# A change to a kernel

A Trainium2 kernel in Tile for eight cores. Each change is traced through the code before it is run; then its result is given, and at the end why.

## The inputs

From the reference program:

~~~python
D_MODEL = 1024
BATCH = 1
SEQ = 512
DEPTH = 2
N_MIXERS = 2
N_HEADS = 16
HEAD_DIM = D_MODEL // N_HEADS
ATTN_WIDTH = N_HEADS * HEAD_DIM
Q_BLOCK = 128
POOL_WINDOWS = (2, 4, 8, 16)
N_POOL_GROUPS = len(POOL_WINDOWS)
POOL_GROUP_DIM = D_MODEL // N_POOL_GROUPS
D_FF = ((8 * D_MODEL // 3 + 255) // 256) * 256
N_ATTN_LAYERS = (DEPTH + 1) // 2
N_POOL_LAYERS = DEPTH // 2
EPS = 1e-6
kernel_name = "stickbreak_pool_interleaved_trunk"
_drawn_inputs = setup_float32
def setup_float32(seed: int = 0) -> dict:
    key = jax.random.key(0)
    ks = jax.random.split(key, 12)
    f32 = jnp.float32
    x = jax.random.normal(ks[0], (BATCH, SEQ, D_MODEL), f32)
    mix_norm = 1.0 + 0.02 * jax.random.normal(ks[1], (DEPTH, D_MODEL), f32)
    ffn_norm = 1.0 + 0.02 * jax.random.normal(ks[2], (DEPTH, D_MODEL), f32)
    attn_w_qkv = jax.random.normal(ks[3], (N_ATTN_LAYERS, D_MODEL, 3 * ATTN_WIDTH), f32) * D_MODEL ** -0.5
    attn_q_norm = 1.0 + 0.02 * jax.random.normal(ks[4], (N_ATTN_LAYERS, HEAD_DIM), f32)
    attn_k_norm = 1.0 + 0.02 * jax.random.normal(ks[5], (N_ATTN_LAYERS, HEAD_DIM), f32)
    attn_w_o = jax.random.normal(ks[6], (N_ATTN_LAYERS, ATTN_WIDTH, D_MODEL), f32) * ATTN_WIDTH ** -0.5
    pool_w = jax.random.normal(ks[7], (N_POOL_LAYERS, N_POOL_GROUPS, POOL_GROUP_DIM, POOL_GROUP_DIM), f32) * POOL_GROUP_DIM ** -0.5
    pool_scale = 1.0 + 0.02 * jax.random.normal(ks[8], (N_POOL_LAYERS, D_MODEL), f32)
    ffn_w_gu = jax.random.normal(ks[9], (DEPTH, D_MODEL, 2 * D_FF), f32) * D_MODEL ** -0.5
    ffn_w_down = jax.random.normal(ks[10], (DEPTH, D_FF, D_MODEL), f32) * D_FF ** -0.5
    return {"x": x, "mix_norm": mix_norm, "ffn_norm": ffn_norm,
            "attn_w_qkv": attn_w_qkv, "attn_q_norm": attn_q_norm, "attn_k_norm": attn_k_norm,
            "attn_w_o": attn_w_o, "pool_w": pool_w, "pool_scale": pool_scale,
            "ffn_w_gu": ffn_w_gu, "ffn_w_down": ffn_w_down}
def setup_float32(seed=0):
    import zlib
    import numpy as np
    out = dict(_drawn_inputs(seed))
    spreads = {}
    factors = {'mix_norm': 2.856,
     'ffn_norm': 3.239,
     'attn_q_norm': 8.0,
     'attn_k_norm': 8.0,
     'pool_scale': 5.133}
    for name, (base, spread) in spreads.items():
        noise = np.random.default_rng([zlib.crc32(name.encode()), seed]).standard_normal(out[name].shape)
        drawn = base * np.exp(spread * noise) if base else spread * noise
        out[name] = __import__('jax').numpy.asarray(drawn.astype(out[name].dtype))
    for name, factor in factors.items():
        out[name] = (out[name] * factor).astype(out[name].dtype)
    return out
def setup_inputs():
    return {k: jnp.asarray(v).astype(jnp.bfloat16) for k, v in setup_float32(0).items()}
~~~

## The kernel

This version passes the check below.

~~~python
import numpy as np
import ml_dtypes
from concourse import mybir, bass
BF = mybir.dt.bfloat16
F16 = mybir.dt.float16
F32 = mybir.dt.float32
ALU = mybir.AluOpType
AF = mybir.ActivationFunctionType
GROUPS = [list(range(8))]
P = 128
D = 1024
S = 512
NC_ = 8
H = 2
T = S // H
OWN = T // NC_
HALO = 16
NB = OWN // 16
PW = OWN + HALO
FF = 2816
FC = FF // NC_
FT = [(0, 128), (128, 128), (256, 96)]
EPS = 1e-6
I32 = mybir.dt.int32
RSQRT_MAGIC = 0x5F3759DF
RS_LEAD = -5.0 / 16.0
WINDOWS = (2, 4, 8, 16)
PIECES = [(i, i + 256) for i in range(0, D, 256)]
def input_shard_spec():
    core = ("core_a", "core_b", "hbm")
    return {
        "attn_w_o": (None, core, None),
        "ffn_w_down": (None, core, None),
    }
def _bf_consts():
    ident = np.eye(128, dtype=np.float32)
    k = np.arange(128)
    upper = (k[:, None] > k[None, :]).astype(np.float32)
    block = ((k[:, None] // 64) == (k[None, :] // 64)).astype(np.float32) / 64.0
    masks = [(k[:, None] < (64 * h + np.arange(64))[None, :]).astype(np.float32) for h in range(2)]
    sel = (k[:, None] % 16 == np.arange(16)[None, :]).astype(np.float32)
    return np.concatenate([ident, upper, block, *masks, sel], axis=1)
def _late_consts():
    k = np.arange(128)
    mod32 = (k[:, None] % 32 == np.arange(32)[None, :]).astype(np.float32)
    sels = []
    for b in range(2):
        m = np.zeros((128, 128), np.float32)
        m[:, 16 * b:16 * b + 16] = k[:, None] % 16 == np.arange(16)[None, :]
        sels.append(m)
    return np.concatenate([mod32, *sels], axis=1)
def _core_tables():
    out = np.zeros((NC_, 4, OWN, H, 2, 4, PW), np.float32)
    for c in range(NC_):
        for h in range(H):
            k = h * T + c * OWN + np.arange(OWN)
            t = h * T + c * OWN + np.arange(PW)
            for i in range(8):
                w = WINDOWS[i // 2]
                d = t[None, :] - k[:, None]
                m = ((d >= 0) & (d < w)) / np.minimum(t + 1, w)[None, :] - (d == 0)
                out[c, i % 4, :, h, i // 4, i % 4] = RS_LEAD * m
    return out.reshape(NC_ * 4 * OWN, -1)
def kernel(tc, ins, outs):
    nc = tc.nc
    x = ins["x"]
    cst_np = _bf_consts()
    W = cst_np.shape[1]
    cst_d = nc.inline_tensor(cst_np.astype(ml_dtypes.bfloat16), name="cst_bf")
    tab_np = _core_tables()
    TW = tab_np.shape[1]
    tab_d = nc.inline_tensor(tab_np.astype(ml_dtypes.bfloat16), name="core_tab")
    cst2_np = _late_consts()
    cst2_d = nc.inline_tensor(cst2_np.astype(ml_dtypes.bfloat16), name="cst2_bf")
    ENG = mybir.EngineType
    with (
        tc.sbuf_pool(name="sb", bufs=1) as sb,
        tc.sbuf_pool(name="wk", bufs=2) as wk,
        tc.psum_pool(name="ps", bufs=1) as ps,
        tc.manual_schedule(engines={ENG.PE, ENG.Activation, ENG.DVE}),
    ):
        x_sb = wk.tile([P, 4, D], BF, name="x_sb", tag="big")
        def load_x(eng, b):
            eng.dma_start(out=x_sb[:, b, :], in_=x[0, b * 128:(b + 1) * 128, :])
        wraw = wk.tile([P, 8, 384], BF, name="wraw", tag="big")
        wqkv = sb.tile([P, 8, 384], F16, name="wqkv")
        wsrc = ins["attn_w_qkv"][0].rearrange("(c p) e -> p c e", p=P)
        def load_w(i):
            nc.sync.dma_start(out=wraw[:, :, i * 128:(i + 1) * 128], in_=wsrc[:, :, bass.ds(pid * 128 + i * 1024, 128)])
        cst = sb.tile([P, W], BF, name="cst")
        nc.scalar.dma_start(out=cst[:, 0:128], in_=cst_d[:, 0:128])
        load_x(nc.sync, 0)
        load_x(nc.scalar, 1)
        pid = nc.sync.partition_id()
        load_w(1)
        load_x(nc.sync, 2)
        load_x(nc.sync, 3)
        load_w(0)
        nc.sync.dma_start(out=cst[:, 128:W], in_=cst_d[:, 128:W])
        load_w(2)
        ident = cst[:, 0:128]
        upper = cst[:, 128:256]
        blk64 = cst[:, 256:384]
        msk = [cst[:, 384 + 64 * h:448 + 64 * h] for h in range(2)]
        sel = cst[:, 512:528]
        prm = sb.tile([44, P], BF, name="prm")
        mixn = sb.tile([16, P], BF, name="mixn")
        nc.scalar.dma_start(out=mixn[:], in_=ins["mix_norm"][:, :].rearrange("l (c p) -> (l c) p", p=P))
        for r, name in ((32, "attn_q_norm"), (33, "attn_k_norm")):
            nc.gpsimd.dma_start(out=prm[r:r + 1, :].rearrange("o (i d) -> o i d", i=2), in_=ins[name][:, :].unsqueeze(1).broadcast_to([1, 2, 64]))
        nc.gpsimd.dma_start(out=prm[16:32, :], in_=ins["ffn_norm"][:, :].rearrange("l (c p) -> (l c) p", p=P))
        nc.gpsimd.memset(prm[0:16, :], 0.0)
        nc.scalar.preload_act_table_set("natural_log_exp_and_others")
        xres = [sb.tile([P, D], BF, name=f"xres{h}") for h in range(H)]
        for h in range(H):
            nc.gpsimd.memset(xres[h][:], 0.0)
        wo = sb.tile([P, D], BF, name="wo")
        nc.sync.dma_start(out=wo[:], in_=ins["attn_w_o"][0])
        for h in range(H):
            nc.sync.dma_start(out=xres[h][0:OWN, :], in_=x[0, bass.ds(pid * OWN + h * T, OWN), :])
        wgu = [sb.tile([P, 8, 2 * FC], BF, name=f"wgu{l}") for l in range(2)]
        wdn = [sb.tile([P, 3, D], BF, name=f"wdn{l}") for l in range(2)]
        wp_raw = wk.tile([P, 8, 256], BF, name="wp_raw", tag="big")
        wp = sb.tile([P, 8, 256], F16, name="wp")
        psc = sb.tile([P, D], BF, name="psc")
        def ffn_pieces(l):
            src = ins["ffn_w_gu"][l].rearrange("(c p) f -> p c f", p=P)
            res = []
            for g in range(2):
                for q in range(2):
                    res.append((wgu[l][:, 4 * q:4 * q + 4, g * FC:(g + 1) * FC], src[:, 4 * q:4 * q + 4, bass.ds(pid * FC + g * FF, FC)]))
            res.append((wdn[l][:, 0:2, :], ins["ffn_w_down"][l, 0:256, :].rearrange("(k p) d -> p k d", p=P)))
            res.append((wdn[l][0:96, 2, :], ins["ffn_w_down"][l, 256:352, :]))
            return res
        for o, i_ in ffn_pieces(0):
            nc.sync.dma_start(out=o, in_=i_)
        nc.sync.dma_start(out=wp_raw[:], in_=ins["pool_w"][0].rearrange("g (k p) e -> p (g k) e", p=P))
        nc.sync.dma_start(out=psc[:], in_=ins["pool_scale"][:, :].broadcast_to([P, D]))
        tab = sb.tile([P, TW], BF, name="tab")
        nc.sync.dma_start(out=tab[:], in_=tab_d[bass.ds(pid * P, P), :])
        cst2 = sb.tile([P, 288], BF, name="cst2")
        nc.sync.dma_start(out=cst2[:], in_=cst2_d[:, :])
        mod32 = cst2[:, 0:32]
        sel128 = [cst2[:, 32 + 128 * b:160 + 128 * b] for b in range(2)]
        later = ffn_pieces(1)
        def load_later(inst):
            o, i_ = later.pop(0)
            dma = nc.sync.dma_start(out=o, in_=i_)
            tc.add_manual_dep(dma.ins, inst.ins.name, mybir.DependencyInfo(mybir.DependencyClass.Sync, mybir.DependencyReason.DATA), reason="keep the queues free")
        ones = sb.tile([P, S], BF, name="ones")
        nc.vector.memset(ones[:], 1.0)
        oned = sb.tile([P, P], BF, name="oned")
        nc.vector.memset(oned[:], 1.0 / D)
        eps_hi = float(np.float32(EPS / P).astype(ml_dtypes.bfloat16))
        eps_lo = float(np.float32(EPS / P - eps_hi).astype(ml_dtypes.bfloat16))
        epst = [sb.tile([P, P], BF, name=f"epst{i}") for i in range(2)]
        for t, v in zip(epst, (eps_hi, eps_lo)):
            nc.vector.memset(t[:], v)
        xr_bank = [ps.tile([P, 512], F32, name=f"xr{h}") for h in range(H)]
        xr = [t[:, 0:8 * OWN].rearrange("p (c t) -> p c t", c=8) for t in xr_bank]
        def keep_clock(n, start=False):
            for i in range(2 * n):
                nc.tensor.matmul(xr_bank[1][:, 256:512], lhsT=ones[:, 0:128], rhs=ones[:, 0:256], start=start and i == 0, stop=True, skip_group_check=True)
        keep_clock(5, True)
        def rsqrt_act(out, in_, bias=0.0):
            nc.scalar.activation(out, in_, AF.Ln, bias=bias)
            return nc.scalar.activation(out, out, AF.Exp, scale=-0.5)
        ss = sb.tile([P, 4], F32, name="ss")
        xT = sb.tile([P, 8, S], BF, name="xT")
        def square(b):
            junk = wk.tile([P, D], BF, name="junk", bufs=1)
            nc.scalar.activation(junk[:], x_sb[:, b, :], AF.Square, accum_out=ss[:, b:b + 1])
        def turn(b):
            t_ps = ps.tile([P, 8, P], BF, name="t_ps", tag="mm", bufs=6)
            for c in range(8):
                nc.tensor.transpose(t_ps[:, c, :], x_sb[:, b, c * 128:(c + 1) * 128], ident)
            dst = xT[:, :, b * 128:(b + 1) * 128]
            nc.vector.tensor_copy(dst, t_ps[:])
        for b in range(2):
            square(b)
            turn(b)
        prm_ps = ps.tile([P, 64], BF, name="prm_ps", tag="mm", bufs=6)
        nc.tensor.transpose(prm_ps[:, 0:16], mixn[:], ident[0:16, 0:16])
        prc = sb.tile([P, 34], F32, name="prc")
        nc.vector.tensor_copy(prc[:, 0:16], prm_ps[:, 0:16])
        pid_t = nc.tensor.partition_id()
        gmix = [prc[:, 8 * l:8 * l + 8] for l in range(2)]
        gsc = sb.tile([P, 32], F32, name="gsc")
        gmix1s = gsc[:, 8:16]
        gffns = [gsc[:, 16 + 8 * l:24 + 8 * l] for l in range(2)]
        qg = prc[:, 32:33]
        kg = sb.tile([P, 2], F32, name="kg")
        nc.vector.memset(kg[:], 0.0)
        def scale_act(i, chunks):
            for c in chunks:
                cs = slice(i * 128, (i + 1) * 128)
                nc.scalar.activation(wqkv[:, c, cs], wraw[:, c, cs], AF.Copy, scale=gmix[0][:, c:c + 1])
        def scale_w(eng, i, chunks=range(8)):
            for c in chunks:
                cs = slice(i * 128, (i + 1) * 128)
                eng.tensor_scalar(wqkv[:, c, cs], wraw[:, c, cs], gmix[0][:, c:c + 1], None, op0=ALU.mult)
        ms = sb.tile([P, 4], F32, name="ms")
        rx = sb.tile([P, 4], F32, name="rx")
        epsb = sb.tile([P, 4, P], BF, name="epsb")
        qT = [sb.tile([P, 4, 64], F16, name=f"qT{h}") for h in range(H)]
        kT = [sb.tile([P, S], F16, name=f"kT{hd}") for hd in range(2)]
        sqk = wk.tile([P, S], BF, name="sqk", bufs=1)
        sqq = [wk.tile([P, T], BF, name="sqq") for h in range(H)]
        rk = wk.tile([P, S], F32, name="rk", bufs=1)
        rq = [wk.tile([P, T], F32, name="rq") for h in range(H)]
        pk = ps.tile([P, S], F32, name="pk", tag="mm", bufs=6)
        pqa = ps.tile([P, T], F32, name="pqa", tag="mm", bufs=6)
        pq = [pqa[:], xr_bank[1][:, 0:T]]
        xTh = xT.rearrange("p c (b h q) -> p c b h q", b=4, h=2)
        def proj_k(lo, hi, cs=range(8)):
            for c in cs:
                nc.tensor.matmul(pk[:, lo:hi], lhsT=wqkv[:, c, 128:256], rhs=xT[:, c, lo:hi], start=c == 0 and lo == 0, stop=c == 7, skip_group_check=True)
        def proj_q(h, cs):
            for c in cs:
                nc.tensor.matmul(pq[h], lhsT=wqkv[:, c, 0:128], rhs=xTh[:, c, :, h, :], start=c == 0, stop=c == 7, skip_group_check=True)
        def mean_eps(pm, w, o):
            for b in range(4):
                nc.tensor.matmul(pm[:, b * w:(b + 1) * w], lhsT=epsb[:, b, :], rhs=ident[:, o:o + w], start=b == 0, stop=False, skip_group_check=True)
        def mean_sq(pm, sq):
            nc.tensor.matmul(pm[:], lhsT=blk64, rhs=sq[:], start=False, stop=True, skip_group_check=True)
        scale_w(nc.vector, 1, range(0, 5))
        scale_act(1, range(5, 8))
        keep_clock(2)
        turn(2)
        square(2)
        proj_k(0, 256, range(0, 4))
        turn(3)
        square(3)
        proj_k(0, 256, range(4, 8))
        proj_k(256, 384)
        nc.tensor.transpose(prm_ps[:, 16:50], prm[0:34, :], ident[0:34, 0:34])
        proj_k(384, 512)
        nc.vector.tensor_copy(prc[:, 16:34], prm_ps[:, 32:50])
        nc.vector.tensor_scalar(ms[:], ss[:], 1.0 / D, EPS, op0=ALU.mult, op1=ALU.add)
        for hd in range(2):
            r = slice(64 * hd, 64 * hd + 64)
            nc.vector.tensor_scalar(kg[r, hd:hd + 1], prc[r, 33:34], 0.125, None, op0=ALU.mult)
        nc.vector.tensor_scalar(epsb[:], ms[:].unsqueeze(2).broadcast_to([P, 4, P]), EPS, None, op0=ALU.mult)
        scale_w(nc.vector, 0, range(3, 8))
        scale_act(0, range(3))
        nc.scalar.activation(sqk[:], pk[:], AF.Square)
        rsqrt_act(rx[:], ms[:])
        scale_w(nc.gpsimd, 2)
        nc.gpsimd.tensor_scalar(gsc[:], prc[:, 0:32], RS_LEAD, None, op0=ALU.mult)
        pmk = ps.tile([P, S], F32, name="pmk", tag="mm", bufs=6)
        proj_q(0, range(0, 3))
        mean_eps(pmk, P, 0)
        mean_sq(pmk, sqk)
        proj_q(0, range(3, 8))
        nc.scalar.activation(rk[:], pmk[:], AF.Ln)
        nc.scalar.activation(sqq[0][:], pq[0], AF.Square)
        nc.scalar.activation(rk[:], rk[:], AF.Exp, scale=-0.5)
        pmq = ps.tile([P, T], F32, name="pmq", tag="mm", bufs=6)
        mean_eps(pmq, 64, 0)
        proj_q(1, range(0, 4))
        mean_sq(pmq, sqq[0])
        proj_q(1, range(4, 8))
        rsqrt_act(rq[0][:], pmq[:])
        nc.scalar.preload_act_table_set("softplus")
        def put_q(h):
            nc.vector.scalar_tensor_tensor(qT[h].rearrange("p b q -> p (b q)"), pq[h], qg, rq[h][:], op0=ALU.mult, op1=ALU.mult)
        def put_k(hd):
            nc.vector.scalar_tensor_tensor(kT[hd][:], pk[:], kg[:, hd:hd + 1], rk[:], op0=ALU.mult, op1=ALU.mult)
        put_k(0)
        put_q(0)
        put_k(1)
        raw = sb.tile([P, T], F32, name="qraw")
        nc.vector.tensor_copy(raw[:], pq[1])
        pq[1] = raw[:]
        def q_b():
            pmq = ps.tile([P, T], F32, name="pmq", tag="mm", bufs=6)
            mean_eps(pmq, 64, 64)
            mean_sq(pmq, sqq[1])
            return pmq
        def proj_v():
            pv = ps.tile([P, 4, 128], F32, name="pv", tag="mm", bufs=6)
            for b in range(4):
                for c in range(8):
                    nc.tensor.matmul(pv[:, b, :], lhsT=xT[:, c, b * 128:(b + 1) * 128], rhs=wqkv[:, c, 256:384],
                                     start=b == 0 and c == 0, stop=b == 3 and c == 7, skip_group_check=True)
            return pv
        v_sb = sb.tile([P, 4, 128], BF, name="v_sb")
        def evac_v(pv):
            for b in range(4):
                nc.vector.tensor_scalar(v_sb[:, b, :], pv[:, b, :], rx[:, b:b + 1], None, op0=ALU.mult)
        recv = [[sb.tile([P, NB, D], BF, name=f"recv{e}{h}") for h in range(H)] for e in range(3)]
        hall = [[sb.tile([P, NB, NC_, 16, 8], BF, name=f"hall{e}{h}") for h in range(H)] for e in range(2)]
        rall = [[sb.tile([P, NC_, 16, NB], F32, name=f"rall{e}{h}") for h in range(H)] for e in range(2)]
        pall = [sb.tile([P, 1 + NC_, 8, HALO], BF, name=f"pall{h}") for h in range(H)]
        nc.vector.memset(pall[0][:, 0], 0.0)
        oall = [sb.tile([P, 8, 256], BF, name="oall0"), sb.tile([P, 2, D], BF, name="oall1")]
        shared = [t[:] for e in recv for t in e] + [t[:] for e in hall + rall for t in e] + [t[:] for t in oall] + [t[:, 1:] for t in pall]
        with tc.collective(replica_groups=GROUPS, shared_outs=shared, sems=23 * H) as cc:
            sem = iter(cc.sems)
            def exchange(out, in_, **kw):
                s = next(sem)
                inc = cc.remote_dma_broadcast_einops(out, in_, remote_sem=s, **kw)
                cc.wait_inc(s, inc, acquire=[out])
            clock = [0.0]
            arrival = {}
            def scatter(e, h, b, src, lo=0, hi=D):
                exchange(recv[e][h][:, b, lo:hi], src[:, lo:hi], rearrange="R (S j) c -> S (R j) c", sizes=dict(S=8))
                arrival[e, h, b] = clock[0] + 2.2 + 0.55 * (hi - lo) / D
            def evac(i, out, in_):
                if i % 2 == 0:
                    nc.vector.tensor_copy(out, in_)
                else:
                    nc.scalar.activation(out, in_, AF.Copy)
            def block_cols(t, k, rows, b):
                return t[0:rows, k, 128 * b:128 * b + 128]
            OFF = [0, 256, 448, 576]
            NQ = [256, 192, 128, 64]
            def mask(t, h):
                for o, st in ((0, 256), (448, 128)):
                    v = t[:, o:o + 64 + st].rearrange("p (i q) -> p i q", q=64)[:, ::st // 64, :]
                    nc.vector.tensor_tensor(v, v, msk[h].unsqueeze(1).broadcast_to([P, 2, 64]), op=ALU.mult)
            class Att:
                pass
            def att_z(h):
                t = Att()
                t.a = wk.tile([P, 2, 640], BF, name="a_sb")
                t.sp = wk.tile([P, 2, 640], BF, name="sp")
                t.z = []
                for hd in range(2):
                    z0 = ps.tile([P, 448], F32, name="z0", tag="mm", bufs=6)
                    z1 = ps.tile([P, 192], F32, name="z1", tag="mm", bufs=6)
                    t.z.append((z0[:], z1[:]))
                    for i in range(4):
                        zt, o = (z0, OFF[i]) if i < 2 else (z1, OFF[i] - 448)
                        nc.tensor.matmul(zt[:, o:o + NQ[i]], lhsT=kT[hd][:, i * 128:(i + 1) * 128], rhs=qT[h][:, i:4, :],
                                         start=i % 2 == 0, stop=i % 2 == 1, skip_group_check=True)
                return t
            def att_sp(t, h, hd, masked=True):
                for zt, o, w in ((t.z[hd][0], 0, 448), (t.z[hd][1], 448, 192)):
                    nc.scalar.activation(t.sp[:, hd, o:o + w], zt, AF.Softplus)
                if masked:
                    mask(t.sp[:, hd], h)
            def att_spn(t, hd):
                for zt in t.z[hd]:
                    nc.scalar.activation(zt, zt, AF.Softplus, scale=-1.0)
            def exp_table():
                nc.scalar.preload_act_table_set("natural_log_exp_and_others")
            def att_tail(t, hd):
                for i in range(4):
                    zt, o = (t.z[hd][0], OFF[i]) if i < 2 else (t.z[hd][1], OFF[i] - 448)
                    nc.tensor.matmul(zt[:, o:o + NQ[i]], lhsT=upper, rhs=t.sp[:, hd, OFF[i]:OFF[i] + NQ[i]],
                                     start=False, stop=i == 3, skip_group_check=True)
                    for k in range(i + 1, 4):
                        nc.tensor.matmul(zt[:, o + NQ[i] - NQ[k]:o + NQ[i]], lhsT=ones[:, 0:128], rhs=t.sp[:, hd, OFF[k]:OFF[k] + NQ[k]],
                                         start=False, stop=k == 3, skip_group_check=True)
            def att_exp(t, h, hd):
                nc.scalar.activation(t.a[:, hd, 0:448], t.z[hd][0], AF.Exp, scale=-1.0)
                nc.scalar.activation(t.a[:, hd, 448:640], t.z[hd][1], AF.Exp, scale=-1.0)
                mask(t.a[:, hd], h)
            def att_av(t, h):
                po = ps.tile([P, 256], F32, name="po", tag="mm", bufs=6)
                for hd in range(2):
                    for i in range(4):
                        nc.tensor.matmul(po[64 * hd:64 * hd + 64, 256 - NQ[i]:256], lhsT=v_sb[:, i, 64 * hd:64 * hd + 64],
                                         rhs=t.a[:, hd, OFF[i]:OFF[i] + NQ[i]], start=i == 0, stop=i == 3, skip_group_check=True)
                ot = sb.tile([P, 1, T], BF, name=f"oT{h}")
                pov = po.rearrange("p (k s b j) -> p b s j k", k=4, s=8, b=2)
                for b in range(NB):
                    dst = block_cols(ot, 0, P, b).rearrange("p (s j k) -> p s j k", s=8, j=4)
                    nc.vector.tensor_copy(dst, pov[:, b])
                return ot
            def attn_out(h, ot, b, engs, split=False):
                part = wk.tile([P, D], BF, name="part", bufs=4)
                for c in range(2):
                    cs = slice(c * 512, (c + 1) * 512)
                    pd = ps.tile([P, 512], F32, name="pd", tag="mm", bufs=6)
                    nc.tensor.matmul(pd[:], lhsT=block_cols(ot, 0, P, b), rhs=wo[:, cs], start=True, stop=True)
                    evac(engs[c], part[:, cs], pd[:])
                    if split:
                        scatter(0, h, b, part, cs.start, cs.stop)
                if not split:
                    scatter(0, h, b, part)
            def start_residual(h):
                for c in range(8):
                    nc.tensor.matmul(xr[h][:, c, :], lhsT=xres[h][:, c * 128:(c + 1) * 128], rhs=ident[:, 0:OWN],
                                     start=c == 0, stop=False, skip_group_check=True)
            def fold(e, h, b):
                for c in range(8):
                    nc.tensor.matmul(xr[h][:, c, 16 * b:16 * b + 16], lhsT=recv[e][h][:, b, c * 128:(c + 1) * 128], rhs=sel,
                                     start=False, stop=False, skip_group_check=True)
            def mean_square(h, sq, w, slot):
                pm = xr_bank[h][:, 8 * OWN + slot:8 * OWN + slot + w]
                for t in epst:
                    nc.tensor.matmul(pm, lhsT=t[:], rhs=ones[:, 0:w], start=False, stop=False, skip_group_check=True)
                for c in range(8):
                    nc.tensor.matmul(pm, lhsT=oned[:], rhs=sq[:, c, :].rearrange("p (b j) -> p j b", b=NB), start=False, stop=c == 7, skip_group_check=True)
                return pm
            def rsqrt_dve(y, pm, fill=()):
                rows, w = y.shape
                t, e_ = (wk.tile([rows, w], F32, name=f"{n}{w}") for n in ("t", "e"))
                fill = list(fill)
                steps = [
                    lambda: nc.vector.tensor_scalar(y[:].bitcast(I32), pm.bitcast(I32), -0.5, RSQRT_MAGIC, op0=ALU.mult, op1=ALU.add),
                ]
                if w == 1:
                    steps.append(lambda: nc.vector.tensor_scalar(e_[:], y[:], y[:], pm, op0=ALU.mult, op1=ALU.mult))
                else:
                    steps.append(lambda: nc.vector.tensor_tensor(t[:], y[:], y[:], op=ALU.mult))
                    steps.append(lambda: nc.vector.tensor_tensor(e_[:], t[:], pm, op=ALU.mult))
                steps += [
                    lambda: nc.vector.scalar_tensor_tensor(t[:], e_[:], -4.2, e_[:], op0=ALU.add, op1=ALU.mult),
                    lambda: nc.vector.scalar_tensor_tensor(t[:], t[:], 7.0, e_[:], op0=ALU.add, op1=ALU.mult),
                    lambda: nc.vector.scalar_tensor_tensor(y[:], t[:], -7.0, y[:], op0=ALU.add, op1=ALU.mult),
                ]
                for f in steps:
                    f()
                    g = fill.pop(0) if fill else None
                    if g:
                        g()
            def gather(e, h, b):
                xg = sb.tile([P, 16, 8], BF, name=f"xg{e}{h}{b}")
                nc.vector.tensor_tensor(xg.rearrange("p j c -> p c j"), xr[h][:, :, 16 * b:16 * b + 16], gffns[e].unsqueeze(2).broadcast_to([P, 8, 16]), op=ALU.mult)
                exchange(hall[e][h][:, b].rearrange("p s j c -> p s (j c)"), xg.rearrange("p j c -> p (j c)"), repeat="R p t -> S p R t")
            def squares(h):
                sq = wk.tile([P, 8, OWN], BF, name="sq")
                nc.scalar.activation(sq[:], xr[h][:], AF.Square)
                return sq
            def gather_rms(e, h, sq):
                pm = mean_square(h, sq, OWN, e * OWN)
                r = sb.tile([P, OWN], F32, name=f"rms{e}{h}")
                rsqrt_dve(r, pm)
                clock[0] += 0.2
                yield clock[0] + 1.5
                exchange(rall[e][h].rearrange("p s j b -> p s (j b)"), r[:], repeat="R p t -> S p R t")
            def ffn(l, h, then):
                act = sb.tile([P, 3, T], BF, name=f"act{l}{h}")
                hv = hall[l][h].rearrange("p b s j c -> p b c (s j)")
                rv = rall[l][h].rearrange("p s j b -> p (s j) b")
                rt = rv.rearrange("p t b -> p b t")
                late = []
                inst = [None]
                def gate_up(dst, m, g, b, start, stop):
                    f0, fn = FT[m]
                    for c in range(8):
                        inst[0] = nc.tensor.matmul(dst[0:fn], lhsT=wgu[l][:, c, g * FC + f0:g * FC + f0 + fn], rhs=hv[:, b, c],
                                                   start=start and c == 0, stop=stop and c == 7, skip_group_check=True)
                        if c % 4 == 3:
                            yield 0.265
                            run_late()
                def load(unit):
                    for _ in range({(0, 1): (0, 1, 2, 2), (1, 0): (3, 5)}.get((l, h), ()).count(unit)):
                        load_later(inst[0])
                def gate(src, fn):
                    gr = wk.tile([P, NB, P], F32, name="gr")
                    si = wk.tile([P, T], BF, name="si")
                    nc.vector.tensor_tensor(gr[0:fn], src[0:fn], rt[0:fn], op=ALU.mult)
                    nc.scalar.activation(si[0:fn], gr[0:fn].rearrange("p b t -> p (b t)"), AF.Silu)
                    return si
                def up(src, fn):
                    ur = wk.tile([P, NB, P], BF, name="ur")
                    nc.vector.tensor_tensor(ur[0:fn], src[0:fn], rt[0:fn], op=ALU.mult)
                    return ur
                def product(m, si, ur):
                    fn = FT[m][1]
                    nc.vector.tensor_tensor(act[0:fn, m, :], si[0:fn], ur[0:fn].rearrange("p b t -> p (b t)"), op=ALU.mult)
                def run_late(force=False):
                    for e in late:
                        e[0] -= 1
                    while late and (force or late[0][0] <= 0):
                        late.pop(0)[1]()
                order = (0, 1) if l == 0 else (1, 0)
                f0, fn = FT[2]
                w3 = wgu[l].rearrange("p c (g f) -> p c g f", g=2)[:, :, :, f0:f0 + fn]
                pg = ps.tile([P, 2, NB, P], F32, name="pg", tag="mm", bufs=6)
                pg = [pg[:, 0], pg[:, 1]]
                if l == 1:
                    pg1 = [ps.tile([P, NB, P], F32, name="pg1", tag="mm", bufs=6) for _ in range(2)]
                pt = None
                def narrow(b):
                    nonlocal pt
                    if pt is None:
                        pt = ps.tile([P, NB, 2, fn], F32, name="pt", tag="mm", bufs=6)
                    for c in range(8):
                        inst[0] = nc.tensor.matmul(pt[:, b], lhsT=hv[:, b, c], rhs=w3[:, c], start=b == order[0] and c == 0, stop=c == 7, skip_group_check=True)
                        if c % 2:
                            yield 0.2
                            run_late()
                first, last = order
                def finish0():
                    res = [(gate, up)[g](pg[g], FT[0][1]) for g in range(2)]
                    late.append([4, lambda: product(0, *res)])
                if l == 1:
                    for m, p_ in ((0, pg), (1, pg1)):
                        for g in range(2):
                            yield from gate_up(p_[g][:, first], m, g, first, m == 1 or g == 0, False)
                            load(2 * m + g)
                else:
                    for i, b in enumerate(order):
                        for g in range(2):
                            yield from gate_up(pg[g][:, b], 0, g, b, i == 0 and g == 0, i == 1)
                            load(2 * i + g)
                    finish0()
                for i, b in enumerate(order):
                    yield from narrow(b)
                    load(4 + i)
                rc = wk.tile([P, NB], F32, name="rc")
                for b in range(NB):
                    jk = wk.tile([P, P], BF, name="jk", bufs=1)
                    nc.vector.scalar_tensor_tensor(jk[:], rv[:, :, b], 1.0, ident, op0=ALU.mult, op1=ALU.mult, accum_out=rc[:, b:b + 1])
                st = wk.tile([P, NB, fn], BF, name="st")
                pr = wk.tile([P, NB, fn], BF, name="pr")
                for b in range(NB):
                    nc.scalar.activation(st[:, b], pt[:, b, 0], AF.Silu, scale=rc[:, b:b + 1])
                for b in range(NB):
                    nc.vector.scalar_tensor_tensor(pr[:, b], pt[:, b, 1], rc[:, b:b + 1], st[:, b], op0=ALU.mult, op1=ALU.mult)
                def turn_product():
                    pa = ps.tile([P, NB, P], BF, name="pa", tag="mm", bufs=6)
                    for b in range(NB):
                        nc.tensor.transpose(pa[0:fn, b, :], pr[:, b], ident)
                    nc.vector.tensor_copy(act[0:fn, 2, :], pa[0:fn].rearrange("p b t -> p (b t)"))
                late.append([6, turn_product])
                if l == 1:
                    for g in range(2):
                        yield from gate_up(pg[g][:, last], 0, g, last, False, g == 1)
                        load(6 + g)
                    finish0()
                else:
                    pg1 = [ps.tile([P, NB, P], F32, name="pg1", tag="mm", bufs=6) for _ in range(2)]
                res = []
                for g in range(2):
                    for b in order:
                        if l == 0 or b == last:
                            yield from gate_up(pg1[g][:, b], 1, g, b, l == 0 and b == first, b == last)
                    load(8 + g)
                    res.append((gate, up)[g](pg1[g], FT[1][1]))
                run_late(True)
                product(1, *res)
                def down(pd, b, lo, hi, ms_):
                    for m in ms_:
                        fn = FT[m][1]
                        nc.tensor.matmul(pd[:, 0:hi - lo], lhsT=block_cols(act, m, fn, b), rhs=wdn[l][0:fn, m, lo:hi], start=m == 0, stop=m == 1)
                    return 0.263 * len(ms_) * (hi - lo) / 512
                def new_pd():
                    return ps.tile([P, 512], F32, name="pd", tag="mm", bufs=6)
                halves_c = ((0, 512), (512, 1024))
                if l == 0 or h == 0:
                    for b in range(NB):
                        part = wk.tile([P, D], BF, name="part", bufs=4)
                        pds = [new_pd(), new_pd()]
                        last = b == NB - 1
                        if not last:
                            for m in (0, 2):
                                for (lo, hi), pd in zip(halves_c, pds):
                                    yield down(pd, b, lo, hi, (m,))
                        for (lo, hi), pd in zip(halves_c, pds):
                            yield down(pd, b, lo, hi, (0, 2, 1) if last else (1,))
                            evac(1, part[:, lo:hi], pd[:])
                            if last:
                                scatter(l + 1, h, b, part, lo, hi)
                        if not last:
                            scatter(l + 1, h, b, part)
                            arrival[l + 1, h, b] += 0.45
                        if b == 0:
                            launch(then)
                else:
                    launch(then)
                    pds = {}
                    for ps_, ms_ in (((0, 1), (0,)), ((0, 1), (2,)), ((0,), (1,)), ((1,), (1,)), ((2,), (0, 2, 1)), ((3,), (0, 2, 1))):
                        for i in ps_:
                            lo, hi = PIECES[i]
                            for b in range(NB):
                                if ms_[0] == 0:
                                    pds[i, b] = new_pd()
                                yield down(pds[i, b], b, lo, hi, ms_)
                                if ms_[-1] == 1:
                                    part = wk.tile([P, 256], BF, name="parth", bufs=8)
                                    evac(b + 1, part[:], pds[i, b][:, 0:hi - lo])
                                    exchange(recv[2][h][:, b, lo:hi], part[:], rearrange="R (S j) c -> S (R j) c", sizes=dict(S=8))
                                    arrival[2, h, b, i] = clock[0] + 2.2
            def after_attention(h):
                for b in range(NB):
                    yield arrival[0, h, b]
                    fold(0, h, b)
                    clock[0] += 0.2
                    yield clock[0] + 0.25
                    gather(0, h, b)
                sq = squares(h)
                yield clock[0] + 1.1
                yield from gather_rms(0, h, sq)
            x3b = sb.tile([P, 8, P], BF, name="x3b")
            nc.gpsimd.memset(x3b[:], 0.0)
            def pool_layer(h):
                sq = wk.tile([P, 8, OWN], BF, name="sqp")
                xg = wk.tile([P, 8, OWN], BF, name="xgp")
                for b in range(NB):
                    yield arrival[1, h, b]
                    fold(1, h, b)
                    clock[0] += 0.2
                nc.vector.tensor_tensor(xg[:], xr[h][:], gmix[1].unsqueeze(2).broadcast_to([P, 8, OWN]), op=ALU.mult)
                nc.scalar.activation(sq[:], xr[h][:], AF.Square)
                yield clock[0] + 1.0
                pm = xr_bank[1 - h][:, 10 * OWN:11 * OWN]
                for t in epst:
                    nc.tensor.matmul(pm, lhsT=t[:], rhs=ones[:, 0:OWN], start=False, stop=False, skip_group_check=True)
                for c in range(8):
                    nc.tensor.matmul(pm, lhsT=oned[:], rhs=sq[:, c, :], start=False, stop=c == 7, skip_group_check=True)
                xt = wk.tile([P, 2, P], BF, name="xt")
                xt_ps = ps.tile([P, 2, P], BF, name="xt_ps", tag="mm", bufs=6)
                for k in range(2):
                    nc.tensor.transpose(xt_ps[:, k, :], xg[:, 4 * k:4 * k + 4, :].rearrange("p c t -> p (c t)"), ident)
                nc.scalar.copy(xt[:], xt_ps[:])
                r = wk.tile([P, OWN], F32, name="rp")
                rsqrt_dve(r, pm)
                jr = wk.tile([P, OWN], BF, name="jr")
                rt = wk.tile([P, 1], F32, name="rt")
                nc.vector.scalar_tensor_tensor(jr[:], r[:], 1.0, mod32, op0=ALU.mult, op1=ALU.mult, accum_out=rt[:])
                mix = wk.tile([P, 2, 4 * PW], BF, name="mix")
                nc.vector.tensor_scalar(mix.rearrange("p k t -> p (k t)"), tab[:, h * 8 * PW:(h + 1) * 8 * PW], rt[:], None, op0=ALU.mult)
                clock[0] += 0.4
                yield clock[0] + 2.1
                pp_ps = ps.tile([P, 8, PW], F32, name="pp_ps", tag="mm", bufs=6)
                for k in range(2):
                    nc.tensor.matmul(pp_ps[:, 4 * k:4 * k + 4, :].rearrange("p c t -> p (c t)"), lhsT=xt[:, k, :], rhs=mix[:, k, :], start=k == 0, stop=k == 1, skip_group_check=True)
                pn = sb.tile([P, 8, HALO], BF, name=f"pn{h}")
                nc.scalar.copy(pn[:], pp_ps[:, :, OWN:])
                exchange(pall[h][:, 1:], pn[:], repeat="R p c t -> S p R c t")
                pp = wk.tile([P, 8, OWN], BF, name="pp")
                nc.scalar.copy(pp[:], pp_ps[:, :, 0:OWN])
                clock[0] += 0.3
                come = clock[0] + 2.8
                yield clock[0] + 0.85
                def project(out, src):
                    for g in range(4):
                        for ec in range(2):
                            for k in range(2):
                                nc.tensor.matmul(out[:, 2 * g + ec], lhsT=wp[:, 2 * g + k, ec * 128:(ec + 1) * 128], rhs=src(2 * g + k),
                                                 start=False, stop=False, skip_group_check=True)
                project(xr[h], lambda c: pp[:, c, :])
                clock[0] += 0.35
                yield clock[0] + 0.2
                gather(1, h, 1)
                yield come
                if h + 1 < H:
                    nc.gpsimd.tensor_copy(pall[h + 1][:, 0], pall[h][:, NC_])
                project(xr[h][:, :, 0:HALO], lambda c: pall[h][:, bass.ds(pid_t, 1), c, :])
                clock[0] += 0.35
                yield clock[0] + 0.2
                gather(1, h, 0)
                sq = squares(h)
                yield clock[0] + 1.1
                yield from gather_rms(1, h, sq)
                if h == H - 1:
                    nc.vector.tensor_copy(x3b[:, :, 0:OWN], xr[h][:])
            def finish_rows():
                for b in range(NB):
                    while (2, 0, b) not in arrival:
                        yield clock[0] + 0.2
                    yield arrival[2, 0, b]
                    fold(2, 0, b)
                    clock[0] += 0.2
                xo = wk.tile([P, 2, 4, OWN], BF, name="xo")
                nc.scalar.copy(xo[:], xr[0].rearrange("p (g k) t -> p k g t", k=2))
                yield clock[0] + 0.75
                ot = sb.tile([P, 2, P], BF, name="ofin0")
                pf = ps.tile([P, 2, P], BF, name="pf", tag="mm", bufs=6)
                for k in range(2):
                    nc.tensor.transpose(pf[:, k, :], xo[:, k].rearrange("p g t -> p (g t)"), ident)
                nc.scalar.copy(ot[:], pf[:])
                clock[0] += 0.15
                exchange(oall[0][:], ot.rearrange("p k d -> p (k d)"), repeat="R p f -> S p R f")
                dst = outs[0][0, 0:T, :].rearrange("(r t) (g f) -> g t r f", r=8, g=4)
                for g in range(4):
                    nc.sync.dma_start(out=dst[g], in_=oall[0][32 * g:32 * g + 32])
            def finish(h):
                yield clock[0] + 1.0
                ot = sb.tile([OWN, D], BF, name=f"ofin{h}")
                pf = xr_bank
                for c in range(8):
                    nc.tensor.matmul(pf[c // 4][:, c % 4 * 128:c % 4 * 128 + 128], lhsT=x3b[:, c, :], rhs=ident, start=c % 4 == 0, stop=False, skip_group_check=True)
                clock[0] += 0.5
                dst = outs[0][0, h * T:(h + 1) * T, :].rearrange("(p b) c -> p b c", b=2)
                for i, (lo, hi) in enumerate(PIECES):
                    src = pf[lo // 512][:, lo % 512:lo % 512 + hi - lo]
                    for b in range(2):
                        while (2, h, b, i) not in arrival:
                            yield clock[0] + 0.2
                        yield arrival[2, h, b, i]
                        nc.tensor.matmul(src, lhsT=sel128[b], rhs=recv[2][h][:, b, lo:hi], start=False, stop=b == 1, skip_group_check=True)
                        clock[0] += 0.26 * (hi - lo) / 512
                    evac(i, ot[:, lo:hi], src[0:OWN])
                    exchange(oall[h][:, :, lo:hi], ot[:, lo:hi], repeat="R (j b) c -> S (R j) b c", sizes=dict(b=2))
                    eng = nc.scalar if i == len(PIECES) - 1 else nc.sync
                    eng.dma_start(out=dst[:, :, lo:hi], in_=oall[h][:, :, lo:hi])
                yield clock[0]
            def out_b(t1):
                yield clock[0]
                att_tail(t1, 1)
                clock[0] += 0.5
                for hd in range(2):
                    att_exp(t1, 1, hd)
                nc.scalar.preload_act_table_set("silu_and_others")
                yield clock[0] + 2.2
                ot = att_av(t1, 1)
                clock[0] += 0.3
                yield clock[0] + 0.9
                start_residual(1)
                for b in range(NB):
                    attn_out(1, ot, b, (0, 1))
                    clock[0] += 0.5
                    yield clock[0] + 0.2
                yield from after_attention(1)
                for k in range(2):
                    nc.vector.tensor_tensor(wp.rearrange("p (g k) e -> p g k e", k=2)[:, :, k, :], wp_raw.rearrange("p (g k) e -> p g k e", k=2)[:, :, k, :],
                                            psc.rearrange("p (g e) -> p g e", g=4), op=ALU.mult)
            chains = []
            def step(ch):
                if not isinstance(ch, list):
                    ch = next(c for c in chains if c[1] is ch)
                clock[0] = max(clock[0], ch[0])
                try:
                    ch[0] = next(ch[1])
                except StopIteration:
                    chains.remove(ch)
            def poll():
                while any(ch[0] <= clock[0] for ch in chains):
                    step(min((ch for ch in chains if ch[0] <= clock[0]), key=lambda ch: ch[0]))
            def launch(gen):
                chains.append([clock[0], gen])
            def drain(gen):
                while any(ch[1] is gen for ch in chains):
                    step(min(chains, key=lambda c: c[0]))
            def run(l, h, then):
                for dur in ffn(l, h, then):
                    clock[0] += dur
                    poll()
            t0 = att_z(0)
            pv = proj_v()
            for hd in range(2):
                att_sp(t0, 0, hd)
                att_spn(t0, hd)
                if hd == 0:
                    nc.vector.tensor_tensor(sqq[1][:], raw[:], raw[:], op=ALU.mult)
            evac_v(pv)
            for hd in range(2):
                att_tail(t0, hd)
            pmq = q_b()
            start_residual(0)
            exp_table()
            for hd in range(2):
                att_exp(t0, 0, hd)
            rsqrt_act(rq[1][:], pmq[:])
            keep_clock(3)
            ot0 = att_av(t0, 0)
            keep_clock(1)
            clock[0] = 100.0
            for b in range(NB):
                attn_out(0, ot0, b, (0, 1), True)
                clock[0] += 0.5
            put_q(1)
            nc.scalar.preload_act_table_set("softplus")
            t1 = att_z(1)
            keep_clock(1)
            chA = after_attention(0)
            launch(chA)
            step(chA)
            att_sp(t1, 1, 0, masked=False)
            att_spn(t1, 0)
            step(chA)
            step(chA)
            step(chA)
            step(chA)
            mask(t1.sp[:, 0], 1)
            att_sp(t1, 1, 1)
            att_tail(t1, 0)
            step(chA)
            step(chA)
            att_spn(t1, 1)
            exp_table()
            keep_clock(1)
            chB = out_b(t1)
            launch(chB)
            pA, pB = pool_layer(0), pool_layer(1)
            run(0, 0, pA)
            drain(chB)
            run(0, 1, pB)
            drain(pA)
            run(1, 0, finish_rows())
            drain(pB)
            run(1, 1, finish(1))
            while chains:
                step(min(chains, key=lambda c: c[0]))
~~~

## The check

Each version is built for the chip and then run in the instruction-level simulator with its race detector on. The run must end, and the outputs must be finite and agree with the reference within bounds. A version can fail by a data race, a semaphore race, a deadlock, NaN or inf, wrong values, a read of memory that it has not written, or a refusal by the build. The simulator fills memory that was never written with NaN and refuses most reads of bytes that still belong to an earlier tile. Tile gives a tile its slot at its first write; tiles of one tag take their slots in the order in which the code first writes them, while other ready work may be reordered; a deadlock over slots is found when the kernel is built.

## Change 1, to the kernel above

~~~diff
--- before.py
+++ after.py
@@ -506,7 +506,7 @@
                 rc = wk.tile([P, NB], F32, name="rc")
                 for b in range(NB):
                     jk = wk.tile([P, P], BF, name="jk", bufs=1)
-                    nc.vector.scalar_tensor_tensor(jk[:], rv[:, :, b], 1.0, ident, op0=ALU.mult, op1=ALU.mult, accum_out=rc[:, b:b + 1])
+                    nc.gpsimd.scalar_tensor_tensor(jk[:], rv[:, :, b], 1.0, ident, op0=ALU.mult, op1=ALU.mult, accum_out=rc[:, b:b + 1])
                 st = wk.tile([P, NB, fn], BF, name="st")
                 pr = wk.tile([P, NB, fn], BF, name="pr")
                 for b in range(NB):
~~~

### Trace

1. The diff has one hunk, in `ffn`. The line that extracts the per-row rms factor moves from `nc.vector.scalar_tensor_tensor` to `nc.gpsimd.scalar_tensor_tensor`. It writes `jk` (tag "jk", bufs=1, [128,128] BF16) and, through `accum_out`, `rc[:, b:b + 1]` (tag "rc", F32, bufs=2). It reads `rv[:, :, b]` (a view of `rall[l][h]`, F32) and `ident` (`cst[:, 0:128]`, BF16). No shape, tag, or index changes.

2. Memory of the operands. `rall` is `sb.tile([P, NC_, 16, NB], F32)`, `ident` sits in `cst`, and `jk` and `rc` come from `wk`; all four are SBUF. The Trainium skill's PSUM page bars GpSimd from PSUM, and none of these is PSUM. Both tensor inputs start at partition 0. The memory rule closes.

3. Shapes. `rall[p, s, j, b]` becomes `rv` as `p (s j) b`, 8*16 = 128 elements at fixed b, with a step of 2 elements. `rv[:, :, 0]` is [128,128] and `rv[:, :, 1]` starts one F32 later, at a 4-byte multiple. `ident` and `jk` are [128,128]. Element alignment holds for both trips, b=0 and b=1.

4. Is the operation itself legal on GpSimd? The line is a three-operand form: (in0 * 1.0) * in1, with a reduction along the free dimension into `accum_out`. Elsewhere the kernel gives `nc.gpsimd` only `memset`, `tensor_scalar` without an accumulator, `tensor_copy` and DMA. Every other `scalar_tensor_tensor` and every other `accum_out` is on `nc.vector` or `nc.scalar`: `put_q`, `put_k`, `rsqrt_dve`, `pr`, `jr`, and `square`. So the passing code gives no instance of this form on the Pool engine.

5. What is known of the accumulator. The Trainium skill's VectorE page says an operation that also writes out its accumulator is two instructions, the main one and an accumulator read; the scalar-operand page places that accumulator in the DVE datapath, among its per-slice resources. ScalarE has its own accumulator output. The GPSIMD page lists memset, tensor_copy, DMA, iota, tensor_tensor and cross-partition work, with no accumulator output. The skill does not state in words that GpSimd refuses `accum_out`, so a refusal is inferred from the accumulator being a feature of the other two engines.

6. If the operation were accepted, is ordering covered? `nc.gpsimd` is outside `tc.manual_schedule(engines={ENG.PE, ENG.Activation, ENG.DVE})`, so Tile may order Pool instructions itself. Dependencies still come from tile accesses. `rall[l][h]` is filled by `exchange`, whose `cc.wait_inc(s, inc, acquire=[out])` names the rall view; a Pool reader is a tracked accessor after that acquire. In the run `ffn(0,0)` the `rall[0][0]` bytes are acquired by the `gather_rms` call reached through `chA`, stepped before `run(0, 0, pA)`.

7. Slots and races. `jk` has one slot; b=1 writes it after b=0 on the same queue, and the tile release covers the write-after-write. `rc` is read by `nc.scalar.activation(..., scale=rc[:, b:b + 1])` and by `nc.vector.scalar_tensor_tensor(pr...)`, now both cross-engine from Pool, ordered by generated semaphores. Each of the four `ffn` calls writes a fresh `rc` with two slots; the third waits on readers of the first. No cycle appears: `rc` depends only on `rall` and `cst`, and one other late piece of work on the Pool queue, `pall[h + 1][:, 0]` copied from `pall[h][:, NC_]`, waits on an exchange of the pool layer. With Pool free to be ordered, that copy and the `rc` work could delay each other, but `pA`'s exchange follows from `scatter(1, 0, b, ...)` of `ffn(0,0)`, after its own `rc`, and `ffn(0,1)` rc does not feed `pall[0]`. No mutual wait results.

8. Numbers. The product with `ident` keeps one nonzero term per row, and the sum over 128 elements is exact in fp32, whichever engine adds. `rc` is F32, so no low-precision accumulation check is newly touched.

9. Weighing. Ordering, slots, shapes and arithmetic close on printed lines. The one open point is the instruction: a scalar-tensor-tensor with an accumulator output on the Pool engine, which step 5 leaves unsupported by any line or listing. That would be met at build, on every schedule, before any value is computed. The forecast is a refusal by the build, with a remaining chance that the builder and the simulator accept the form on Pool and the version passes.

Verdict before the run: the build refuses it (chance of passing: 36 in 100).

### Result

The version was refused by the build.

~~~text
ValueError: I-733: Engine Pool is invalid for TensorScalarPtr instruction. Must be DVE. A scalar_tensor_tensor runs only on the Vector engine (DVE), and the compiler refuses the program. Use nc.vector.scalar_tensor_tensor
~~~

## Trying a fix

Step 9 forecast this refusal. Message I-733 names Pool and TensorScalarPtr, which is the moved `nc.gpsimd.scalar_tensor_tensor`; the form itself needs DVE, whatever step 5 says of `accum_out`. The diagonal pick must stay on Pool, so plain `tensor_tensor` has to supply both product and sum.

~~~diff
--- before.py
+++ after.py
@@ -505,7 +505,9 @@
                     load(4 + i)
                 rc = wk.tile([P, NB], F32, name="rc")
-                for b in range(NB):
-                    jk = wk.tile([P, P], BF, name="jk", bufs=1)
-                    nc.gpsimd.scalar_tensor_tensor(jk[:], rv[:, :, b], 1.0, ident, op0=ALU.mult, op1=ALU.mult, accum_out=rc[:, b:b + 1])
+                jk = wk.tile([P, NB, P], F32, name="jk", bufs=1)
+                nc.gpsimd.tensor_tensor(jk[:], rt[0:P], ident.unsqueeze(1).broadcast_to([P, NB, P]), op=ALU.mult)
+                for w in (64, 32, 16, 8, 4, 2):
+                    nc.gpsimd.tensor_tensor(jk[:, :, 0:w], jk[:, :, 0:w], jk[:, :, w:2 * w], op=ALU.add)
+                nc.gpsimd.tensor_tensor(rc[:], jk[:, :, 0], jk[:, :, 1], op=ALU.add)
                 st = wk.tile([P, NB, fn], BF, name="st")
                 pr = wk.tile([P, NB, fn], BF, name="pr")
~~~

Pool now receives only two-input multiplies and adds. Seven halvings reduce 128 columns to one, and each sum has a single nonzero F32 term, so `rc` stays exact. `jk` grows from 256 to 1024 bytes per partition, in one slot. The remaining risks are the mixed F32 and BF16 inputs on Pool, and Pool work waiting on `rall` beside the collective sends. The existing `pall` copy on Pool waits on an exchange in the same way. Chance of passing: 82 in 100.

The patched version passed the check.

The run confirms that Pool takes `tensor_tensor` with mixed F32 and BF16 inputs here, and that the added order on Pool causes no race or deadlock; the patched version was not run on a chip. The patch cures the fault and keeps the work on Pool. It gives up the fused form: two instructions with `accum_out` become eight, and `jk` holds both blocks in F32. No other printed line has the same slip.

## Why change 1 failed

The rule that decides the case comes from the message: `scalar_tensor_tensor` is a Vector-engine form, whatever its operands and their memory. Before the change the `rc` line stood on `nc.vector`, as does every other use of the form, and that is what protected it. The `nc.gpsimd.tensor_scalar` line that writes `gsc` is a different form, and it passes on Pool.

On a chip. The build refuses this version, so no program exists and nothing reaches a chip.

The trace in hindsight. The forecast was right, though its stated ground was partly off. Step 4 came nearest, by noting that the passing code gives no instance of this form on the Pool engine. Step 5 rested the refusal on "the accumulator being a feature of the other two engines", an inference; the message does not mention the accumulator, and no run tried one on Pool. Step 9 joins both. Steps 6 and 7 traced the refused form, which never ran; the patched version ran other Pool instructions with the same dependences on `rall` and toward `rc`, and it passed with no race and no mutual wait. The exact sum of step 8 holds for its halving adds too, in F32.

To carry over. When a change moves a Vector instruction to GpSimd, check that the exact instruction form is allowed on Pool before tracing ordering or slots; `scalar_tensor_tensor` is refused there, although `tensor_scalar` with mult and no accumulator and `tensor_tensor` with mult and add are accepted on Pool in this kernel, the second as the patched version shows.
